# A change to a kernel

A Trainium2 kernel in raw Bass for eight cores. Each change is traced through the code before it is run; then its result is given, and at the end why.

## The inputs

From the reference program:

~~~python
D_MODEL = 1024
BATCH = 8
SEQ = 2048
DEPTH = 1
DEC_BATCH = 128
DEC_SEQ = 8
PAST_LEN = 16384
PAGE_SIZE = 128
D_A = D_MODEL
D_B = D_MODEL
K_A = 3
K_B = 31
PLE_DIM = 256
EPS = 1e-6
LN_EPS = 1e-5
SPLITS = [D_A, 2 * D_A, 3 * D_A, 4 * D_A,
          4 * D_A + D_B, 4 * D_A + 2 * D_B, 4 * D_A + 3 * D_B,
          4 * D_A + 3 * D_B + D_MODEL]
D_IN = 4 * D_A + 3 * D_B + 2 * D_MODEL
kernel_name = "hybrid_shortconv_conformer_conv_decoder_step"
def setup_inputs(seed: int = 0) -> dict:
    key = jax.random.key(seed)
    ks = jax.random.split(key, 24)
    f32 = jnp.float32
    def nrm(k, shape, scale):
        return jax.random.normal(k, shape, f32) * scale
    return {
        "x_prompt": nrm(ks[0], (BATCH, SEQ, D_MODEL), 1.0),
        "x_sample": nrm(ks[1], (DEC_BATCH, DEC_SEQ, D_MODEL), 1.0),
        "state_conv_a": nrm(ks[2], (DEPTH, DEC_BATCH, K_A - 1, D_A), 1.0),
        "state_conv_b": nrm(ks[3], (DEPTH, DEC_BATCH, K_B - 1, D_B), 0.5),
        "p_prompt": nrm(ks[4], (DEPTH, BATCH, SEQ, PLE_DIM), 1.0),
        "p_sample": nrm(ks[5], (DEPTH, DEC_BATCH, DEC_SEQ, PLE_DIM), 1.0),
        "g_mix": 1.0 + nrm(ks[6], (DEPTH, D_MODEL), 0.02),
        "w_in": nrm(ks[7], (DEPTH, D_MODEL, D_IN), D_MODEL ** -0.5),
        "w_conv_a": nrm(ks[8], (DEPTH, K_A, D_A), K_A ** -0.5),
        "w_out_a": nrm(ks[9], (DEPTH, D_A, D_MODEL), D_A ** -0.5),
        "w_conv_b": nrm(ks[10], (DEPTH, K_B, D_B), K_B ** -0.5),
        "b_conv_b": nrm(ks[11], (DEPTH, D_B), 0.02),
        "ln_g": 1.0 + nrm(ks[12], (DEPTH, D_B), 0.02),
        "ln_b": nrm(ks[13], (DEPTH, D_B), 0.02),
        "w_out_b": nrm(ks[14], (DEPTH, D_B, D_MODEL), D_B ** -0.5),
        "w_o": nrm(ks[15], (DEPTH, D_MODEL, D_MODEL), D_MODEL ** -0.5),
        "w_pe": nrm(ks[16], (DEPTH, PLE_DIM, D_MODEL), PLE_DIM ** -0.5),
        "g_ple": 1.0 + nrm(ks[17], (DEPTH, D_MODEL), 0.02),
        "w_pg": nrm(ks[18], (DEPTH, D_MODEL, D_MODEL), D_MODEL ** -0.5),
        "g_final": 1.0 + nrm(ks[19], (D_MODEL,), 0.02),
    }
~~~

## The kernel

This version passes the check below. Parts that the changes do not touch are left out, as marked.

~~~python
import collections
import contextlib
import numpy as np
import concourse.bass as bass
import concourse.mybir as mybir
from concourse.bass_utils import run_bass_kernel_spmd
F32 = mybir.dt.float32
BF16 = mybir.dt.bfloat16
AF = mybir.ActivationFunctionType
ALU = mybir.AluOpType
D = 1024
NCH = 8
EPS = 1e-6
LN_EPS = 1e-5
NTOK = 2176
NP = 1024
NS = 128
TM = NP + NS
NPH = 16
NCOL = 64
W = 2 + NCOL
NRING = 12
NXS = 5
V_GMIX, V_GPLE, V_B2, V_LNG, V_LNB, V_WCA, V_WB = 0, 8, 16, 24, 32, 40, 64
NV = 128
BLOCKS = [
    dict(row0=0, t0=0, ns=0, nt=8, g0=0),
    dict(row0=1024, t0=1024, ns=NS, nt=9, g0=8),
]
def token_rows():
    rows = []
    for b in BLOCKS:
        for ph in range(NPH):
            rows += [b["t0"] + NPH * i + ph for i in range(NCOL)]
    rows += list(range(2048, NTOK))
    return np.array(rows)
def unit_order():
    units = []
    for b in range(len(BLOCKS)):
        o = [("bg", 0), ("bv", 0), ("bg", 1), ("bv", 1)]
        for j in range(NCH):
            o += [("ah", j), ("ac", j), ("az", j), ("ab", j)]
            if j + 2 < NCH:
                o += [("bg", j + 2), ("bv", j + 2)]
        o += [("ga", 0), ("zb", 0), ("zb", 1), ("oa", 0), ("ga", 1), ("oa", 1), ("zb", 2), ("ga", 2), ("oa", 2)]
        o += [("zb", j) for j in range(3, NCH)]
        for j in range(NCH):
            if j >= 3:
                o += [("ga", j), ("oa", j)]
            o += [("gb", j), ("ob", j)]
        units += [(b, kind, j) for kind, j in o]
    return units
UNITS = unit_order()
NU = len(UNITS) // len(BLOCKS)
UPOS = {u: t for t, u in enumerate(UNITS)}
WCOL = dict(bg=5, bv=4, ah=2, ac=1, az=3, ab=0, ga=7, zb=6, gb=8)
NSLOT = [3, 2]
NBANK = [2, 3]
def bank_of(b, kind, j):
    t = UPOS[b, kind, j] - b * NU
    return (t % NSLOT[b]) * NBANK[b]
HEAD_BANK = {("bg", 0): (2, 4), ("bv", 0): (3, 5), ("bg", 1): (0, 6), ("bv", 1): (1, 7)}
def unit_count(b, kind, j):
    return 8 * b + j + 1 + (2 if kind in ("bg", "bv") else 0)
CLOSING = [("gb", 0), ("gb", 1), ("gb", 2)] + [(k, j) for j in range(3, NCH) for k in ("ga", "gb")]
# ... lines 66 to 78 stand in the diff
def pair_table(order, last):
    ring = [6, 0, 4, 2]
    cut = len(order) - len(last)
    at = {u: ring[i % 4] for i, u in enumerate(order[:cut])}
    for u, i in zip(order[cut:], last):
        at[u] = ring[(cut + i) % 4]
    return at
PAIR_AT = [pair_table(PAIRS[0], (0, 1, 3, 0, 2)), pair_table(PAIRS[1], ())]
def pair_of(b, kind, t):
    return PAIR_AT[b][kind, t]
def pair_before(b, kind, t):
    p = PAIRS[b].index((kind, t))
    same = [u for u in PAIRS[b][:p] if PAIR_AT[b][u] == PAIR_AT[b][kind, t]]
    return same[-1] if same else None
FIRST = [[0, 1], []]
NEXT = [[[t + 2] if t < 5 else [7, 8] if t == 5 else [] for t in range(8)], [[] for _ in range(9)]]
def x_order():
    o = []
    for b, blk in enumerate(BLOCKS):
        o += [("next", n) for n in FIRST[b]]
        o.append(("own", blk["g0"]))
        for t in range(blk["nt"]):
            if t + 1 < blk["nt"] and not (b == 0 and t == 6):
                o.append(("own", blk["g0"] + t + 1))
            if b == 0 and t == 5:
                o += [("next", 7), ("own", 7), ("next", 8)]
            else:
                o += [("next", n) for n in NEXT[b][t]]
    return o
XORDER = x_order()
XPOS = {u: i for i, u in enumerate(XORDER)}
NX0 = BLOCKS[0]["nt"] + BLOCKS[1]["nt"]
def turn_counts():
    n, out = [0, 0, 0], {}
    for b, blk in enumerate(BLOCKS):
        for t in range(2, blk["nt"]):
            n[t % 3] += 1
            out[b, t] = n[t % 3]
    return out
TURNS = turn_counts()
def stores_before(b, t):
    return t // 3 + ([3, 3, 2][t % 3] if b == 1 else 0)
XBF = {(b, t): 8 * b + t + 1 for b in range(2) for t in range(8)}
def square_order():
    o = [("h", t) for t in range(8)]
    for b, blk in enumerate(BLOCKS):
        g0, nt = blk["g0"], blk["nt"]
        o += [("n", n) for n in FIRST[b]]
        if b == 0:
            for t in range(5):
                o += [("a", t), ("n", t + 2)] + ([("b", t - 1)] if t > 0 else [])
            o += [("a", 5), ("n", 7), ("b", 4), ("n", 8), ("a", 6), ("a", 7), ("b", 5), ("b", 6), ("b", 7)]
            continue
        for t in range(nt):
            o.append(("a", g0 + t))
            if t > 0:
                o.append(("b", g0 + t - 1))
        o.append(("b", g0 + nt - 1))
    return o + [("b", 17)]
SQUARES = square_order()
SQPOS = {k: i for i, k in enumerate(SQUARES)}
COL_HEAD, COL_A, COL_B, COL_N = 0, 8, 25, 43
COUNTERS = (
    ["bg", "bv", "ah", "ac", "az", "ab", "ga", "oa", "zb", "gb", "ob"]
    + ["turned", "conv", "convs", "lnsum", "proj", "turn", "emb", "gate"]
# ... lines 144 to 162 left out
    def wait_ge(self, sem, value):
        if self.passed.get(sem.name, 0) < value:
            self.e.wait_ge(sem, value)
            self.passed[sem.name] = value
def build_program():
    nc = bass.Bass("TRN2", target_bir_lowering=False)
    def din(name, shape):
        return nc.dram_tensor(name, shape, F32, kind="ExternalInput").ap()
    def dout(name, shape):
        return nc.dram_tensor(name, shape, F32, kind="ExternalOutput").ap()
# ... lines 173 to 192 left out
    with contextlib.ExitStack() as st:
        def sb(name, shape, dt):
            return st.enter_context(nc.sbuf_tensor("t_" + name, shape, dt))
        class Region:
# ... lines 197 to 199 left out
            def at(self, lo, n, dt):
# ... lines 201 to 218 left out
        ring = [sb(f"ring{i}", [128, D], BF16) for i in range(NRING)]
        YA = Region("ya", NCH * TM * 2)
        yaT = YA.b.rearrange("p (k n) -> p k n", k=NCH)
        gfin = YA.at(0, D, F32)
        gmixb = YA.at(4096, D, F32)
        pT = YA.at(8192, 2 * TM, BF16).rearrange("p (q n) -> p q n", q=2)
        CB = Region("c", NCH * TM * 4)
        cbuf = CB.f.rearrange("p (k n) -> p k n", k=NCH)
        ybT = CB.at(0, NCH * TM, BF16).rearrange("p (k n) -> p k n", k=NCH)
        mT = CB.at(NCH * TM * 2, NCH * TM, BF16).rearrange("p (k n) -> p k n", k=NCH)
        ybuf = [CB.at(o, D, F32) for o in (0, 4096, 12288)]
        RB = NCOL * W * 2
        WR = Region("wr", 36864)
        wcv = [WR.at(4096 * i, 2 * D, BF16) for i in range(2)]
        RS = [WR.at(8192 + 2048 * i, D, BF16) for i in range(2)]
        tt = [WR.at(12288 + 32 * W * i, 16 * W, BF16).rearrange("p (r w) -> p r w", w=W) for i in range(2)]
        o = 12288 + 64 * W
        R = [WR.at(o + RB * i, RB // 2, BF16) for i in range(2)]
        Zs = WR.at(o + 2 * RB, 768, F32)
        wo_t = [WR.at(2048 * k, D, BF16) for k in range(NCH)]
        wpg_t = [WR.at(16384 + 2048 * k, D, BF16) for k in range(NCH)]
        wpe_t = [WR.at(32768 + 2048 * k, D, BF16) for k in range(2)]
        TA = Region("ta", 3 * TM * 4)
        tas = [TA.at(TM * 4 * i, TM, F32) for i in range(3)]
        u2T = [TA.at(2048 * i, D, BF16).rearrange("p (k t) -> p k t", k=NCH) for i in range(3)]
        junk = TA.at(6144, D, BF16)
        sprod = TA.at(8192, 8 * NS, F32)
        TP = Region("tmp", 6 * TM * 4)
        tmp = [TP.at(TM * 4 * i, TM, F32) for i in range(6)]
        t_gate, t_h, t_z, t_tap, t_Z, t_sq = tmp
        identf = t_Z[:, 0:128]
        Abuf = [TP.at(TM * 4 * i, D, F32) for i in range(3)]
        Bbuf = [TP.at(TM * 4 * (3 + i), D, F32) for i in range(3)]
        SX = 128 + NP + 32 + NS
        XV = Region("xv", 2 * SX * 4 + 3 * 2048)
        sext = [XV.at(SX * 4 * i, SX, F32) for i in range(2)]
        vt = [XV.at(2 * SX * 4 + 2048 * i, D, BF16) for i in range(2)]
        Zv = XV.at(2 * SX * 4 + 4096, D, BF16)
        xs = [XV.at(4096 * i, D, F32) for i in range(4)] + [CB.at(8192, D, F32)]
        AC = Region("acc", 2 * TM * 4)
        accs = AC.at(0, TM, F32)
        accq = AC.at(TM * 4, TM, F32)
        xb = [AC.at(2048 * i, D, BF16) for i in range(2)]
        xn = [AC.at(4096 + 2048 * i, D, BF16) for i in range(2)]
        xh = [AC.at(2048 * i, D, BF16) for i in range(4)]
        ps = st.enter_context(nc.psum_tensor("ps", [128, 8, 512], F32))
        psb = ps.bitcast(BF16)
        psf = ps.rearrange("p b n -> p (b n)")
# ... lines 267 to 271 left out
        pair_out = dict(A=s.hres, T=s.u2c, pe=s.emul, pg=s.gtanh)
# ... lines 273 to 275 left out
        s_wo = [s.wo0, s.wo1, s.wo2, s.wo3, s.wo4, s.wo5, s.wo6, s.wo7]
# ... lines 277 to 307 left out
        def tensor_program(e):
            pe = Engine(e)
            def mm(out, lhsT, rhs, start, stop, pos=None):
                if pos is None:
                    return e.matmul(out, lhsT=lhsT, rhs=rhs, start=start, stop=stop, skip_group_check=True)
                return e.matmul(out, lhsT=lhsT, rhs=rhs, start=start, stop=stop, tile_position=pos,
                                skip_group_check=True)
            def slot_free(t):
# ... lines 316 to 319 left out
                elif t - n >= NSLOT[b]:
                    ob, okind, oj = UNITS[t - NSLOT[b]]
                    pe.wait_ge(unit_out[okind], unit_count(ob, okind, oj))
                elif b == 1:
                    for kind, i in PAIRS[0][-5:]:
                        p = pair_of(0, kind, i)
                        if p < 6 and (p in (0, 2) if t == n else p in (2, 4)):
                            pe.wait_ge(pair_out[kind], i + 1)
            def weights(t):
                pe.wait_ge(s_w[t % NRING], 16 * (t // NRING + 1))
                return ring[t % NRING]
            def columns(b):
                return [(0, 512), (512, 1024)] + ([(1024, TM)] if BLOCKS[b]["ns"] else [])
            def from_u(b, kind, j):
# ... lines 334 to 336 left out
                for lo, hi in columns(b):
# ... lines 338 to 342 left out
                    for k in range(NCH):
                        i = mm(pf(b, kind, j, lo, hi), w[:, 128 * k:128 * k + 128], uT[:, k, lo:hi], k == 0, k == 7)
                i.then_inc(unit_done[kind], 1)
            def from_y(b, kind, j):
# ... lines 347 to 349 left out
                for k in range(NCH):
                    pe.wait_ge(s.ya if kind == "oa" else s.yb, 8 * b + k + 1)
                    src = yaT if kind == "oa" else ybT
                    for lo, hi in columns(b):
                        i = mm(pf(b, kind, j, lo, hi), w[:, 128 * k:128 * k + 128], src[:, k, lo:hi], k == 0, k == 7)
                i.then_inc(unit_done[kind], 1)
            def conv(b, j):
# ... lines 357 to 362 left out
                elif j > 0:
# ... lines 364 to 370 left out
                for r in range(16):
                    for q in range(4):
                        g = 16 * q + r
                        i = mm(psf[32 * q:32 * q + 32, 3072 + 64 * r:3072 + 64 * r + 64],
                               wcv[v][0:96, 32 * g:32 * g + 32], R[v][0:96, g * W:g * W + NCOL], True, True, (0, 32 * q))
                i.then_inc(s.conv, 1)
            def conv_s(j):
# ... lines 378 to 380 left out
                for r in range(16):
                    for q in range(4):
                        g = 16 * q + r
                        i = mm(psf[32 * q:32 * q + 32, 3072 + 32 * r:3072 + 32 * r + 32],
# ... lines 385 to 388 left out
            def head():
                pe.wait_ge(s.zero, 1)
                def fill(n):
                    for _ in range(n):
                        mm(ps[:, 1, :], Zv[:, 0:128], Zv[:, 0:512], True, True)
# ... lines 394 to 399 left out
                    for k in range(NCH):
                        i = e.transpose(out=psb[:, 6 + t % 2, 128 * k:128 * k + 128],
                                        in_=xh[t % 4][:, 128 * k:128 * k + 128], identity=idb[:])
                    i.then_inc(s.turned, 1)
                def part(u, lo, hi):
                    b_, kind, j = UNITS[u]
                    bank = HEAD_BANK[kind, j][lo // 512]
                    w = weights(u)
                    pe.wait_ge(s.ut, hi // 128)
                    for k in range(NCH):
                        i = mm(ps[:, bank, lo % 512:lo % 512 + hi - lo], w[:, 128 * k:128 * k + 128], uT[:, k, lo:hi],
                               k == 0, k == 7)
                    return i
                for t in range(5):
                    turn(t)
                    fill(6)
                turn(5)
                fill(2)
                part(0, 0, 512).then_inc(s.bg, 1)
                turn(6)
                part(1, 0, 512).then_inc(s.bv, 1)
                turn(7)
                part(0, 512, 768)
                part(1, 512, 768)
                part(0, 768, 1024).then_inc(s.bg, 1)
                part(1, 768, 1024).then_inc(s.bv, 1)
                part(2, 0, 512).then_inc(s.bg, 1)
                part(2, 512, 1024).then_inc(s.bg, 1)
                part(3, 0, 512).then_inc(s.bv, 1)
                part(3, 512, 1024).then_inc(s.bv, 1)
            def norm_sums(b):
                TQ = (NP + BLOCKS[b]["ns"]) // 4
                pe.wait_ge(s.csum, 8 * b + 8)
                pe.wait_ge(s.csumsq, 7 * b + 7)
                for q in range(4):
                    for bank, src in ((6, accs), (7, accq)):
                        i = mm(ps[32 * q:32 * q + 32, bank, 0:TQ], onesq[:], src[:, TQ * q:TQ * q + TQ], True, True,
                               (0, 32 * q))
                i.then_inc(s.lnsum, 1)
            def pair_free(b, kind, t):
                before = pair_before(b, kind, t)
                if before is not None:
                    okind, ot = before
                    if okind == "T":
                        pe.wait_ge(s.u2c, 2 * b + 2)
                    else:
                        pe.wait_ge(pair_out[okind], BLOCKS[b]["g0"] + ot + 1)
            def proj(b, t):
                pair_free(b, "A", t)
                p = pair_of(b, "A", t)
                for k in range(NCH):
                    pe.wait_ge(s.m, 8 * b + k + 1)
                    pe.wait_ge(s_wo[k], 16 * (b + 1))
                    for h in range(2):
# ... lines 454 to 459 stand in the diff
                pe.wait_ge(s.pt, 16 * (b + 1))
                for q in range(2):
                    pe.wait_ge(s_we[q], 16 * (b + 1))
                    for h in range(2):
                        i = mm(ps[:, p + h, :], pT[:, q, 128 * t:128 * t + 128], wpe_t[q][:, 512 * h:512 * h + 512],
                               q == 0, q == 1)
                i.then_inc(s.emb, 1)
            def gate(b, t):
                pair_free(b, "pg", t)
                p = pair_of(b, "pg", t)
                if t < 2:
                    pe.wait_ge(s.u2c, 2 * b + t + 1)
                else:
                    pe.wait_ge(s_u2d[t % 3], 16 * TURNS[b, t])
                closing = b == 1 and t == 8
                order = [(k, h) for h in range(2) for k in range(NCH)] if closing else \
                    [(k, h) for k in range(NCH) for h in range(2)]
                for k, h in order:
                    pe.wait_ge(s.wscaled, 8 * b + k + 1)
                    i = mm(ps[:, p + h, :], u2T[t % 3][:, k, :], wpg_t[k][:, 512 * h:512 * h + 512], k == 0, k == 7)
                    if closing and k == 7:
                        i.then_inc(s.gate, 1)
                if not closing:
                    i.then_inc(s.gate, 1)
            def turn_tile(b, t):
                pe.wait_ge(s.xbf, XBF[b, t])
                for k in range(NCH):
                    i = e.transpose(out=psb[:, pair_of(b, "T", 0) + t, 128 * k:128 * k + 128],
                                    in_=xb[t][:, 128 * k:128 * k + 128], identity=idb[:])
                i.then_inc(s.turn, 1)
            for b, blk in enumerate(BLOCKS):
                if b == 0:
                    head()
                else:
                    for j in range(2):
                        from_u(b, "bg", j)
                        from_u(b, "bv", j)
                for j in range(NCH):
                    from_u(b, "ah", j)
                    if b == 0 and j == 1:
                        conv(b, 0)
                    elif 1 < j < 7 or b == 1 and j > 0:
                        conv(b, j)
                    from_u(b, "ac", j)
                    if b == 1 and j == 7:
                        conv_s(7)
                    elif j == 7:
                        conv(b, 7)
                    from_u(b, "az", j)
                    if (b, j) in ((1, 0), (0, 1)):
                        conv(b, j)
                    elif b == 1 and j < 7:
                        conv_s(j)
                    from_u(b, "ab", j)
                    if j + 2 < NCH:
                        from_u(b, "bg", j + 2)
                        if b == 1 and j == 0:
                            conv_s(0)
                        from_u(b, "bv", j + 2)
                for kind, j in (u[1:] for u in UNITS[b * NU + 6 * NCH:(b + 1) * NU]):
                    if kind in ("oa", "ob"):
                        from_y(b, kind, j)
                    else:
                        from_u(b, kind, j)
# ... lines 524 to 544 stand in the diff
                ac.wait_ge(s.squared, SQPOS[kind, i])
                e.activation(out=dst[:, 0:n], in_=src, func=AF.Square, scale=0.0625 if kind == "a" else 0.03125,
                             accum_out=ssq[:, col:col + 1]).then_inc(s.squared, 1)
            def head_tanh(j, h):
                n = 2 * j + h + 1
                ac.wait_ge(s.bg, n)
                dst = t_gate if j == 0 else t_sq
                bank = HEAD_BANK["bg", j][h]
                e.activation(out=dst[:, 512 * h:512 * h + 512], in_=ps[:, bank, :], func=AF.Tanh,
                             scale=0.5).then_inc(s.e_bg, 1)
            def glu_tanh(b, j):
                c, T = 8 * b + j, NP + BLOCKS[b]["ns"]
                ac.wait_ge(s.bg, c + 3)
                if b == 1 and j == 0:
                    ac.wait_ge(s.eadd, 7)
                ac.wait_ge(s.e_bv, c + 2)
                e.activation(out=t_gate[:, 0:T], in_=pf(b, "bg", j, 0, T), func=AF.Tanh, scale=0.5).then_inc(s.e_bg, 1)
            def conv_halo(b, j):
                c, v = 8 * b + j, j % 2
                if b == 0:
                    ac.wait_ge(s.tt, c + 1)
                    e.copy(out=halo_t[:, j, :, :], in_=tt[v][:, :, 64:66]).then_inc(s.vkept, 1)
                else:
                    ac.wait_ge(s.vkept, j + 1)
                    if j >= 2:
                        ac.wait_ge(s_rr[v], 192 * (c // 2))
                    else:
                        ac.wait_ge(s.proj if j == 0 else s.gate, 8)
                    e.copy(out=tt[v][:, :, 0:2], in_=halo_t[:, j, :, :]).then_inc(s.vhalo, 1)
            def sample_history(j):
                v = j % 2
                ac.wait_ge(s_vh[v], 16 * (j // 2 + 1))
                e.activation(out=RS[v][0:96, :], in_=RS[v][0:96, :], func=AF.Copy, scale=2.0).then_inc(s.vhist, 1)
            def square_conv(b, j):
                c, T = 8 * b + j, NP + BLOCKS[b]["ns"]
                ac.wait_ge(s.t2, c + 1)
                if b == 1:
                    ac.wait_ge(s.csamp, j + 1)
                if j == 0:
                    dst = accq
                    if b == 0:
                        ac.wait_ge(s.ut, 8)
                    else:
                        ac.wait_ge(s.xnn, 9)
                        ac.wait_ge(s.und0, 16 * 5)
                        ac.wait_ge(s.und1, 16 * 4)
                else:
                    dst = t_sq
                    ac.wait_ge(s.csumsq, 7 * b + j - 1)
                    ac.wait_ge(s.e_bv, 4)
                    if b == 1:
                        ac.wait_ge(s.yout, 8)
                e.activation(out=dst[:, 0:T], in_=cbuf[:, j, 0:T], func=AF.Square, bias=vcol(V_B2, j)).then_inc(s.csq, 1)
            def short_in(b, j):
# ... lines 599 to 617 left out
            def short_shift(b, j):
                c, F = 8 * b + j, sext[j % 2]
                tail = F[:, 128 + 14 * 64:1152].rearrange("p (r n) -> p r n", r=2)
                ac.wait_ge(s.sext, c + 1)
                e.copy(out=F[:, 0:128].rearrange("p (r n) -> p r n", r=2)[:, :, 1:64],
                       in_=tail[:, :, 0:63]).then_inc(s.slast, 1)
                if b == 0:
                    ac.wait_ge(s.shalo, c + 1)
                    e.copy(out=halo_s[:, j, :].unsqueeze(2), in_=tail[:, :, 63:64]).then_inc(s.skept, 1)
                else:
                    e.copy(out=skeep[:, j, 0:2].unsqueeze(2), in_=tail[:, :, 63:64])
# ... lines 629 to 637 left out
            def merge_gate(b, kind, j):
# ... lines 639 to 646 left out
                else:
# ... lines 648 to 651 left out
                    elif p < 4:
# ... lines 653 to 658 left out
            def norm_gate(b, j):
# ... lines 660 to 663 left out
                elif j < 3:
# ... lines 665 to 676 left out
            def rows_bf16(b, t):
                g = BLOCKS[b]["g0"] + t
                ac.wait_ge(s.hres, g + 1)
                if t in (2, 3):
                    ac.wait_ge(s.turn, 2 * b + t - 1)
                elif t > 3:
                    ac.wait_ge(s_u2d[(t - 2) % 3], 16 * TURNS[b, t - 2])
                e.copy(out=xb[t % 2], in_=Abuf[t % 3]).then_inc(s.xbf, 1)
            def gate_tanh(b, t, h=None):
                g, p = BLOCKS[b]["g0"] + t, pair_of(b, "pg", t)
# ... lines 687 to 695 left out
            def next_squares(n, ahead=False):
                k, there = x_slot("next", n)
                ac.wait_ge(s_xs[k], there)
                square_rows("n", n, xs[k], COL_N + n, dst=xb[1] if ahead else junk)
# ... lines 700 to 715 left out
            for b, blk in enumerate(BLOCKS):
                nt, g0 = blk["nt"], blk["g0"]
                if b == 1:
                    glu_tanh(b, 0)
                    conv_halo(b, 0)
                    glu_tanh(b, 1)
                    conv_halo(b, 1)
                    sample_history(0)
                for j in range(NCH):
                    short_in(b, j)
                    if b == 0 and j < 2:
                        conv_halo(b, j)
                    elif b == 0 and j + 1 < NCH:
                        conv_halo(b, j)
                    if b == 0 and j == 1:
                        square_conv(b, 0)
                    if b == 0 and 1 < j < 7:
                        square_conv(b, j)
                    short_shift(b, j)
                    short_gate(b, j)
                    if b == 0 and j in (1, 7):
                        square_conv(b, j)
                    if b == 1 and j > 0:
                        square_conv(b, j)
                    if j + 2 < NCH:
                        glu_tanh(b, j + 2)
                        if b == 1:
                            if j == 0:
                                square_conv(b, 0)
                            conv_halo(b, j + 2)
                    if b == 1 and j + 1 < NCH:
                        sample_history(j + 1)
                    if b == 0 and j == 6:
                        conv_halo(b, 7)
                merge_gate(b, "ga", 0)
                norm_gate(b, 0)
                norm_gate(b, 1)
                merge_gate(b, "ga", 1)
                norm_silu(b, 0)
                norm_gate(b, 2)
                norm_silu(b, 1)
                merge_gate(b, "ga", 2)
                norm_silu(b, 2)
                for j in range(3, NCH):
                    norm_gate(b, j)
                    norm_silu(b, j)
                for j in range(NCH):
                    if j >= 3:
                        merge_gate(b, "ga", j)
                    merge_gate(b, "gb", j)
                    if j >= 4:
                        scale_gate_rows(b, 2 * j - 8)
                        scale_gate_rows(b, 2 * j - 7)
                for n in FIRST[b]:
                    next_squares(n, True)
                def row_squares(t):
                    ac.wait_ge(s.eadd, g0 + t + 1)
                    square_rows("b", g0 + t, Bbuf[t % 3], COL_B + g0 + t)
# ... lines 774 to 788 stand in the diff
                    next_squares(7)
                    rows_bf16(b, 6)
                    row_squares(4)
                    next_squares(8)
                    rows_bf16(b, 7)
                    gate_tanh(b, 5)
                    own_squares(6)
                    own_squares(7)
                    gate_tanh(b, 6)
                    row_squares(5)
                    gate_tanh(b, 7)
                    row_squares(6)
                    row_squares(7)
                    continue
                for t in range(nt):
                    if t > 0:
                        gate_tanh(b, t - 1)
# ... lines 806 to 812 stand in the diff
                        gate_tanh(b, t, 1)
                    if t > 0:
                        row_squares(t - 1)
                t = nt - 1
                if b == 1:
                    row_root(g0 + t - 1)
                    for h in range(2):
                        ac.wait_ge(s.eadd, g0 + nt + h)
                        square_rows("b", g0 + t + h, Bbuf[t % 3][:, 512 * h:512 * h + 512], COL_B + g0 + t + h, 512)
                    row_root(g0 + t)
                    ac.wait_ge(s.yout, g0 + nt + 1)
                    e.dma_start(out=y_d[NTOK - 128:NTOK, 512:1024], in_=ybuf[t % 3][:, 512:1024]).then_inc(s.yh1, 16)
        def vector_program(e):
            dv = Engine(e)
            def head_value(j, h):
                n = 2 * j + h + 1
                dv.wait_ge(s.bv, n)
                dv.wait_ge(s.e_bg, n)
                src = t_gate if j == 0 else t_sq
                lo, hi = 512 * h, 512 * h + 512
                e.scalar_tensor_tensor(out=vt[j][:, lo:hi], in0=src[:, lo:hi], scalar=1.0,
                                       in1=ps[:, HEAD_BANK["bv", j][h], :], op0=ALU.add, op1=ALU.mult).then_inc(s.e_bv, 1)
            def glu_value(b, j):
                c, v, T = 8 * b + j, j % 2, NP + BLOCKS[b]["ns"]
                dv.wait_ge(s.e_bg, c + 3)
                dv.wait_ge(s.bv, c + 3)
                dv.wait_ge(s.zv, c - 1)
                if b == 1 and j < 2:
                    dv.wait_ge(s.hres, 8)
                    dv.wait_ge(s.xnn, 9)
                val = pf(b, "bv", j, 0, T)
                i = e.scalar_tensor_tensor(out=vt[v][:, :], in0=t_gate[:, 0:NP], scalar=1.0, in1=val[:, 0:NP],
                                           op0=ALU.add, op1=ALU.mult)
                if b == 1:
                    if j >= 2:
                        dv.wait_ge(s.vks, j - 1)
                        dv.wait_ge(s.stap, 8 * (j - 1))
                    e.scalar_tensor_tensor(
                        out=vkeep[v][:, 0:32].rearrange("p (h c) -> p h c", c=2),
                        in0=phases(t_gate[:, 0:NP])[:, :, 62:64], scalar=1.0, in1=phases(val[:, 0:NP])[:, :, 62:64],
                        op0=ALU.add, op1=ALU.mult)
                    i = e.scalar_tensor_tensor(out=vkeep[v][:, 32:160], in0=t_gate[:, NP:T], scalar=1.0,
                                               in1=val[:, NP:T], op0=ALU.add, op1=ALU.mult)
                i.then_inc(s.e_bv, 1)
            def by_phases(b, j):
                c, v = 8 * b + j, j % 2
                dv.wait_ge(s.e_bv, 2 * c + 2 if c < 2 else c + 3)
                if c > 0:
                    dv.wait_ge(s.tt, c)
                vin = vt[v].rearrange("p (h b n) -> p b h n", h=NPH, b=2)
                zout = Zv.rearrange("p (b r h c) -> p b h r c", b=2, r=16, h=NPH)
                for n in range(2):
                    i = e.transpose(out=zout[:, n], in_=vin[:, n])
                i.then_inc(s.zv, 1)
# ... lines 867 to 871 left out
                if b == 1 and j < 2:
                    dv.wait_ge(s.proj if j == 0 else s.gate, 8)
# ... lines 874 to 893 left out
            def taps(b, j, ks):
# ... lines 895 to 898 left out
                for k in ks:
# ... lines 900 to 903 left out
                    elif c > 0:
# ... lines 905 to 931 left out
            def conv_turn(b, j):
                c = 8 * b + j
                dv.wait_ge(s.t1, c + 1)
                if b == 1:
                    dv.wait_ge(s.proj, 8)
# ... lines 937 to 973 left out
            def norm_factors(b):
# ... lines 975 to 981 left out
                e.transpose(out=sums, in_=ps[:, 6, 0:TQ])
                e.transpose(out=sqs, in_=ps[:, 7, 0:TQ]).then_inc(s.lnv, 1)
# ... lines 984 to 999 left out
            def merged(b, kind, j):
# ... lines 1001 to 1017 left out
                e.tensor_tensor(out=mT[:, j, 0:T], in0=tas[j % 3][:, 0:T], in1=g[:, 0:T],
# ... lines 1019 to 1035 left out
            def last_rows_bf16():
                g, p = 16, pair_of(1, "A", 8)
                k, there = x_slot("own", g)
                dv.wait_ge(s.proj, g + 1)
                dv.wait_ge(s_xs[k], there)
                dv.wait_ge(s_u2d[6 % 3], 16 * TURNS[1, 6])
                e.scalar_tensor_tensor(out=halves(xb[0]), in0=ps[:, p:p + 2, :], scalar=0.5, in1=halves(xs[k]),
                                       op0=ALU.mult, op1=ALU.add).then_inc(s.xlast, 1)
            def tile_turned(b, t):
                dv.wait_ge(s.turn, 2 * b + t + 1)
                e.tensor_copy(out=u2T[t], in_=psb[:, pair_of(b, "T", 0) + t, :].rearrange("p (k t) -> p k t", t=128)
                              ).then_inc(s.u2c, 1)
            def residual(b, t):
                g, p = BLOCKS[b]["g0"] + t, pair_of(b, "A", t)
                k, there = x_slot("own", g)
                dv.wait_ge(s.proj, g + 1)
                dv.wait_ge(s_xs[k], there)
                if t >= 3:
                    dv.wait_ge(s.xbf, g - 2)
                    dv.wait_ge(s.squared, SQPOS["a", g - 3] + 1)
                    dv.wait_ge(s.eadd, g - 2)
                e.scalar_tensor_tensor(out=halves(Abuf[t % 3]), in0=ps[:, p:p + 2, :], scalar=0.5, in1=halves(xs[k]),
                                       op0=ALU.mult, op1=ALU.add).then_inc(s.hres, 1)
            def gated(b, t, h=None):
                g, p = BLOCKS[b]["g0"] + t, pair_of(b, "pe", t)
                B = Bbuf[t % 3]
# ... lines 1062 to 1067 left out
            def embedded(b, t, h=None):
                g = BLOCKS[b]["g0"] + t
                A, B = Abuf[t % 3], Bbuf[t % 3]
                lo, hi = (0, D) if h is None else (512 * h, 512 * h + 512)
                dv.wait_ge(s.emul, g + 1 + (h or 0))
                e.scalar_tensor_tensor(out=B[:, lo:hi], in0=B[:, lo:hi], scalar=0.5, in1=A[:, lo:hi], op0=ALU.mult,
# ... lines 1074 to 1090 left out
            def next_rows(n):
                k, there = x_slot("next", n)
                dv.wait_ge(s.nrs, n + 1)
                dv.wait_ge(s.gmix, 16)
                dv.wait_ge(s_xs[k], there)
                if n >= 2:
                    dv.wait_ge(s_und[n % 2], 16 * (n // 2))
                else:
                    dv.wait_ge(s.nadd, 8)
                e.scalar_tensor_tensor(out=xn[n % 2], in0=xs[k], scalar=rsd[:, COL_N + n:COL_N + n + 1], in1=gmixb,
                                       op0=ALU.mult, op1=ALU.mult).then_inc(s.xnn, 1)
# ... lines 1102 to 1139 left out
            for b, blk in enumerate(BLOCKS):
                nt, g0 = blk["nt"], blk["g0"]
# ... lines 1142 to 1144 left out
                        by_phases(b, j)
                for j in range(NCH):
                    if b == 1 and j > 0 or 1 < j < 7:
                        conv_out(b, j)
                        conv_turn(b, j)
                    elif j == 1:
                        conv_out(b, 0)
                        conv_turn(b, 0)
                    short_in(b, j)
                    if b == 0 and j == 7:
                        conv_out(b, j)
                        conv_turn(b, j)
                    if b == 1 and j == 7:
                        sample_conv_out(7)
                    taps(b, j, [0, 1])
                    if b == 1 and j == 7:
                        norm_sums(b, 7)
                    if b == 0 and j > 0:
                        norm_sums(b, j - (j == 1))
                    if (b, j) in ((1, 0), (0, 1)):
                        conv_out(b, j)
                        conv_turn(b, j)
                    elif b == 1 and j < 7:
                        sample_conv_out(j)
                    taps(b, j, [2])
                    short_gate(b, j)
                    short_out(b, j)
                    if b == 0 and j == 1:
                        norm_sums(b, 1)
                    if b == 1 and j == 0:
                        sample_conv_out(0)
                        norm_sums(b, 0)
                    if b == 1 and 0 < j < 7:
                        norm_sums(b, j)
                    if j + 2 < NCH:
                        glu_value(b, j + 2)
                        by_phases(b, j + 2)
                norm_factors(b)
                merged(b, "oa", 0)
                norm(b, 0)
                norm(b, 1)
                if b == 1:
                    merged(b, "oa", 1)
                norm_out(b, 0)
                if b == 0:
                    merged(b, "oa", 1)
                norm(b, 2)
                norm_out(b, 1)
                merged(b, "oa", 2)
                for j in range(2, NCH):
                    if j + 1 < NCH:
                        norm(b, j + 1)
                    norm_out(b, j)
                for j in range(NCH):
# ... lines 1199 to 1217 stand in the diff
                    gated(b, 4)
                    residual(b, 6)
                    embedded(b, 4)
                    next_rows(7)
                    residual(b, 7)
                    out_rows(b, 4)
                    next_rows(8)
                    gated(b, 5)
                    embedded(b, 5)
                    gated(b, 6)
                    embedded(b, 6)
                    out_rows(b, 5)
                    gated(b, 7)
                    embedded(b, 7)
                    out_rows(b, 6)
                    out_rows(b, 7)
# ... lines 1234 to 1242 stand in the diff
                        residual(b, t + 1)
                    out_rows(b, t - 1)
                gated(b, nt - 2)
                embedded(b, nt - 2)
                t = nt - 1
                if b == 1:
                    for h in range(2):
                        gated(b, t, h)
                        embedded(b, t, h)
                    row_reciprocal(g0 + t - 1)
                    out_rows(b, t - 1)
                    c0 = COL_B + g0 + t
                    dv.wait_ge(s.squared, SQPOS["b", g0 + nt] + 1)
                    e.tensor_tensor(out=ssq[:, c0:c0 + 1], in0=ssq[:, c0:c0 + 1], in1=ssq[:, c0 + 1:c0 + 2],
                                    op=ALU.add).then_inc(s.zero, 1)
                    row_reciprocal(g0 + t)
                    out_rows(b, t, 0)
                    out_rows(b, t, 1)
        def gpsimd_program(e):
            po = Engine(e)
            def weight(t):
                if t >= len(UNITS):
                    return
                if t >= NRING:
                    b, kind, j = UNITS[t - NRING]
                    po.wait_ge(unit_done[kind], unit_count(b, kind, j))
                e.dma_start(out=ring[t % NRING][:, :], in_=w_src(t)).then_inc(s_w[t % NRING], 16)
            made = [0]
            def inv_root(kind, i, col, out_sem):
                po.wait_ge(s.squared, SQPOS[kind, i] + 1)
                e.tensor_scalar(out=ssq[:, col:col + 1], in0=ssq[:, col:col + 1],
                                scalar1=4.0 * EPS if kind == "a" else EPS, scalar2=None,
                                op0=ALU.add).then_inc(s.msq, 1)
                made[0] += 1
                po.wait_ge(s.msq, made[0])
                e.tensor_tensor(out=rsd[:, col:col + 1], in0=ssq[:, col:col + 1], in1=mhalf[:, 0:1],
                                op=ALU.pow).then_inc(out_sem, 1)
            def conv_weight(b, j):
                c, v = 8 * b + j, j % 2
                if j >= 2:
                    po.wait_ge(s.conv, c - 1)
                    if b == 1:
                        po.wait_ge(s.convs, j - 1)
                elif b == 1:
                    po.wait_ge(s.proj, 8)
                e.dma_start(out=wcv[v][0:96, :], in_=w_cv[j, :, :]).then_inc(s_cw[v], 16)
            def sample_history(j):
                v = j % 2
                if j >= 2:
                    po.wait_ge(s.convs, j - 1)
                else:
                    po.wait_ge(s.proj, 8)
                e.dma_start(out=RS[v][0:96, :], in_=sb_d[j, :, :]).then_inc(s_vh[v], 16)
            def sample_taps(j):
# ... lines 1297 to 1321 left out
            def resident(b, n):
# ... lines 1323 to 1328 left out
                if n < 8:
                    e.dma_start(out=wo_t[n], in_=w_o[128 * n:128 * n + 128, :]).then_inc(s_wo[n], 16)
                elif n < 16:
# ... lines 1332 to 1348 left out
            for b, blk in enumerate(BLOCKS):
                nt, g0, n0 = blk["nt"], blk["g0"], b * NU
# ... lines 1351 to 1376 left out
                for n in FIRST[b]:
# ... lines 1378 to 1395 left out
                for t in range(nt):
                    inv_root("a", g0 + t, COL_A + g0 + t, s.ars)
                    if 0 < t and t + 1 < nt:
                        inv_root("b", g0 + t - 1, COL_B + g0 + t - 1, s.brs)
        def sync_program(e):
# ... lines 1401 to 1421 left out
            def shifted(b, j):
# ... lines 1423 to 1430 left out
                elif b == 1:
# ... lines 1432 to 1455 left out
            for b, blk in enumerate(BLOCKS):
                nt, g0 = blk["nt"], blk["g0"]
# ... lines 1458 to 1491 left out
                for n in FIRST[b]:
# ... lines 1493 to 1500 left out
                for t in range(nt):
                    if t + 1 < nt:
# ... lines 1503 to 1515 left out
                sp.wait_ge(s.yout, g0 + nt)
                if b == 0:
                    e.dma_start(out=y_d[rows(b, nt - 1), :], in_=ybuf[(nt - 1) % 3]).then_inc(s_yd[(nt - 1) % 3], 16)
                else:
                    e.dma_start(out=y_d[NTOK - 128:NTOK, 0:512], in_=ybuf[(nt - 1) % 3][:, 0:512]).then_inc(s.yh0, 16)
# ... lines 1521 to 1616 left out
~~~

## The check

Each version is built for the chip and then run in the instruction-level simulator with its race detector on. The run must end, and the outputs must be finite and agree with the reference within bounds. A version can fail by a data race, a semaphore race, a deadlock, NaN or inf, wrong values, a read of memory that it has not written, or a refusal by the build. The simulator fills memory that was never written with NaN and refuses most reads of bytes that still belong to an earlier tile. The race detector takes semaphore waits and drains, with what follows from them, as order. Queue order serves between TensorE's matmuls and transposes, except in the row-tile case below; on another engine it does not order a compute instruction's write after an earlier compute instruction's read, whatever the distance. It also counts as data races, when nothing orders them, two engines on one PSUM bank and 32-partition quadrant, reads included; two matmuls from different row tiles of one tiling mode into one bank and quadrant; and two Pool instructions in which different Q7 cores both read or both write the same 16 partitions, the cores being counted from each operand's start partition. A wait on an engine's compute instruction covers its earlier compute instructions. Most reads of SBUF or PSUM bytes last written under another tensor's name are refused, padding included.

## Change 1, to the kernel above

~~~diff
--- before.py
+++ after.py
@@ -66,13 +66,13 @@
 def closing_tmp(kind, j):
     return CLOSING.index((kind, j)) % 4
 def pair_order(nt, ahead):
-    o = [("A", 0), ("A", 1), ("T", 0)]
+    o = [("A", 0), ("A", 1), ("A", 2), ("T", 0)]
     for t in range(nt):
         o += [("pe", t)]
         if ahead and t + 3 == nt:
             o += [("A", nt - 1)]
         o += [("pg", t)]
-        if t + 2 < nt and not (ahead and t + 3 == nt):
+        if 0 < t and t + 2 < nt and not (ahead and t + 3 == nt):
             o += [("A", t + 2)]
     return o
 PAIRS = [pair_order(8, True), pair_order(9, False)]
@@ -454,6 +454,18 @@
                         i = mm(ps[:, p + h, :], mT[:, k, 128 * t:128 * t + 128], wo_t[k][:, 512 * h:512 * h + 512],
                                k == 0, k == 7)
                 i.then_inc(s.proj, 1)
+            def first_proj(b):
+                for ks in (range(NCH - 1), (NCH - 1,)):
+                    for t in range(2):
+                        p = pair_of(b, "A", t)
+                        for k in ks:
+                            pe.wait_ge(s.m, 8 * b + k + 1)
+                            pe.wait_ge(s_wo[k], 16 * (b + 1))
+                            for h in range(2):
+                                i = mm(ps[:, p + h, :], mT[:, k, 128 * t:128 * t + 128],
+                                       wo_t[k][:, 512 * h:512 * h + 512], k == 0, k == 7)
+                        if k == 7:
+                            i.then_inc(s.proj, 1)
             def embed(b, t):
                 pair_free(b, "pe", t)
                 p = pair_of(b, "pe", t)
@@ -524,21 +536,20 @@
                     if kind == "ga" and j == 0:
                         norm_sums(b)
                 pe.wait_ge(s.lnv, 6 * (b + 1))
-                proj(b, 0)
                 pe.wait_ge(s.e_oa, 8 * b + 8)
                 pe.wait_ge(s.e_gb, 8 * b + 8)
-                proj(b, 1)
+                first_proj(b)
                 pe.wait_ge(s.e_ob, 8 * b + 8)
+                proj(b, 2)
                 turn_tile(b, 0)
-                for kind, t in PAIRS[b][3:]:
+                turn_tile(b, 1)
+                for kind, t in PAIRS[b][4:]:
                     if kind == "A":
                         proj(b, t)
                     elif kind == "pe":
                         embed(b, t)
                     else:
                         gate(b, t)
-                        if t == 0:
-                            turn_tile(b, 1)
         def scalar_program(e):
             ac = Engine(e)
             def square_rows(kind, i, src, col, n=D, dst=junk):
@@ -774,15 +785,17 @@
                 def own_squares(t):
                     square_rows("a", g0 + t, Abuf[t % 3], COL_A + g0 + t)
                 rows_bf16(b, 0)
+                rows_bf16(b, 1)
                 if b == 0:
                     own_squares(0)
-                    rows_bf16(b, 1)
                     next_squares(2)
+                    rows_bf16(b, 2)
                     for t in range(1, 5):
                         gate_tanh(b, t - 1)
                         own_squares(t)
                         next_squares(t + 2)
-                        rows_bf16(b, t + 1)
+                        if t > 1:
+                            rows_bf16(b, t + 1)
                         row_squares(t - 1)
                     gate_tanh(b, 4)
                     own_squares(5)
@@ -806,7 +819,9 @@
                     if t + 1 == nt:
                         ac.wait_ge(s.hres, g0 + nt)
                     own_squares(t)
-                    if t + 2 < nt:
+                    if t == 0:
+                        rows_bf16(b, 2)
+                    elif 1 < t and t + 2 < nt:
                         rows_bf16(b, t + 1)
                     if t + 1 == nt:
                         gate_tanh(b, t, 0)
@@ -1199,19 +1214,19 @@
                     if j >= 3:
                         merged(b, "oa", j)
                     merged(b, "ob", j)
-                for n in FIRST[b][:1]:
+                for n in FIRST[b]:
                     next_rows(n)
                 residual(b, 0)
-                for n in FIRST[b][1:]:
-                    next_rows(n)
+                residual(b, 1)
                 tile_turned(b, 0)
-                residual(b, 1)
                 tile_turned(b, 1)
+                residual(b, 2)
                 if b == 0:
                     next_rows(2)
                     for t in range(1, 5):
                         gated(b, t - 1)
-                        residual(b, t + 1)
+                        if t > 1:
+                            residual(b, t + 1)
                         embedded(b, t - 1)
                         next_rows(t + 2)
                         out_rows(b, t - 1)
@@ -1234,9 +1249,9 @@
                     continue
                 for t in range(1, nt - 1):
                     gated(b, t - 1)
-                    if t + 2 < nt:
+                    if 1 < t and t + 2 < nt:
                         residual(b, t + 1)
-                    else:
+                    elif t > 1:
                         last_rows_bf16()
                     embedded(b, t - 1)
                     if t + 2 == nt:
~~~

### Trace

1. Hunks in order.
 - `pair_order`: A2 moves ahead of T0, so the PSUM pairs of the first six entries change.
 - `first_proj`: A0 and A1 are built together, k=0..6 for both and then k=7; touches `s.proj`.
 - TensorE main loop: waits regrouped, then `proj(b, 2)`, both `turn_tile`, and a tail from `PAIRS[b][4:]`.
 - ScalarE block 0 and block 1: `rows_bf16(b, 1)` and `rows_bf16(b, 2)` come earlier (`xb`, `s.xbf`).
 - VectorE head: both first `next_rows`, then residuals 0 and 1, both `tile_turned`, then residual 2.
 - VectorE block 1 loop: `residual(b, 2)` dropped from t=1.

2. Pair table. The new order is A0, A1, A2, T0, pe0, pg0, pe1, pg1, A3, and so on. With ring [6,0,4,2]: A0@6, A1@0, A2@4, T0@2, pe0@6, pg0@0, pe1@4, pg1@2, A3@6. Entry 6 (pe1) and all later ones keep their index, so the last five of block 0 and the `slot_free` loop over `PAIRS[0][-5:]` do not change. Block 0 has 25 entries as before; A7 still sits between pe5 and pg5. Block 1 still gets A8 after pg6.

3. Are the first banks free? In block 0 the last units are oa7 (t=69, bank 0), gb7 (t=70, bank 2) and ob7 (t=71, bank 4). In block 1 gb7 has banks 0-2 and ob7 banks 3-5.
 - A0@6 follows the `s.lnv` wait.
 - A1@0 follows `s.e_oa` and `s.e_gb` at 8b+8.
 - A2@4 and T0@2,3 follow `pe.wait_ge(s.e_ob, 8 * b + 8)`.
 Every old reader of these banks is covered in both blocks.

4. `first_proj`. The pass over k=0..6 ends with k=6, so `if k == 7` adds no increment. The second pass increments `s.proj` once for A0 and once for A1, in that order. The two open groups use banks 6,7 and 0,1. The Trainium skill says that a start clears written-bits only over its own bank and quadrants, so neither group clears the other's. Start occurs at k=0 only. `s.m` is awaited up to 8b+8, which comes from merged ob 7; that work needs no projection, so no cycle arises here.

5. Reuse inside the ring. pe0@6 has A0 before it and waits `s.hres` g0+1. pg0@0 waits for A1 (g0+2). pe1@4 waits for A2 (g0+3). pg1@2 has T before it and takes the `okind == "T"` branch, `s.u2c` at 2b+2. A3@6 waits `s.emul` g0+1. Both transposes write banks 2 and 3 while VectorE reads 6,7 or 0,1. `tile_turned(b, 0)` reads bank 2 while TensorE may write bank 3: different banks, so no collision.

6. `xb[1]` on ScalarE. `next_squares(n, True)` writes `xb[1]`. Formerly `own_squares(0)`, with its wait on `s.squared`, stood before `rows_bf16(b, 1)`; now it follows. Is the second write unordered? `rows_bf16` waits `s.hres`. The new VectorE order puts `next_rows(0)` and `next_rows(1)` before `residual(b, 0)`, and `next_rows(1)` waits `s.nrs` 2, which GpSimd raises after `s.squared` counts that square. Thus hres 1 already implies that both squares are done. `next_rows(1)` ahead of `residual(b, 1)`, as before the change, closes this.

7. `xb[0]` for tile 2. `rows_bf16(b, 2)` waits `s.turn` 2b+1, tile 0's transpose, before overwriting. Tile 3 waits 2b+2; tile 4 waits `s_u2d[2]`, tile 2's transfer. The `XBF` values need tiles 0, 1, 2, ... in issue order. Block 0 gives 0, 1, 2, then 3 at t=2. Block 1 gives 0, 1, 2 at t=0, 3 at t=2, and 7 at t=6. All eight occur once.

8. `Abuf[2]` earlier. `residual(b, 2)` writes `tmp[2]`, whose closing use is gb6 (index 10, 10%4=2), read by VectorE in `merged`. The residual waits `s.proj` g+1; TensorE had waited `s.m` 8b+8 by then, so that read is finished. Residual 0 over gb7's `tmp[0]` is closed the same way. Residual 5 still waits xbf, squared and eadd.

9. `next_rows(1)` earlier writes `xn[1]` over `accq`. The TensorE read of `accq` ended before `s.lnsum`, whose sums VectorE consumed in `norm_factors` long before. It also waits `s.nadd` 8. No new exposure.

10. Square order: own 0, next 2, own 1, next 3, row 0 is still what `SQUARES` lists, so the waits on exact positions hold. VectorE block 1: t=1 gives no residual, t=2..6 give 3..7, t=7 gives `last_rows_bf16` and then residual 8. Each residual occurs once; `s.hres` stays in order.

11. Deadlock over the x slots. `XORDER` starts next0, next1, own0, own1, next2, own2, next3. Residual 2 now precedes `next_rows(2)` on VectorE, whereas formerly it followed. If sync issued the transpose of next row 2, which needs `s.xnn` 3, before loading own 2, VectorE would wait for ever. Those sync lines are left out. The printed orders alone show no cycle: next2 and own2 are adjacent loads, and with five slots in turn own2 would reuse next0's, whose row is consumed before residual 0. ScalarE's `rows_bf16(b, 2)` comes after `next_squares(2)`, so `s.nrs` 3 does not depend on it. This point stays a residual risk.

12. TensorE against VectorE: proj 2 needs no VectorE result past `e_ob` and `s.m` 8b+8; turn 1 needs hres g0+2; pe1 needs residual 2, which precedes `gated(b, 0)`. The chain advances.

13. Weighing. No printed line shows a fault; bank waits follow the regenerated table. The riskiest new access is the write of `xb[1]` before `own_squares(0)`, closed by `for n in FIRST[b]: next_rows(n)` ahead of `residual(b, 0)`. The remaining doubt is the hidden sync order of step 11, which would give a deadlock. The forecast is a pass.

Verdict before the run: it passes the check (chance of passing: 66 in 100).

### Result

The version failed with a data race.

~~~text
PsumBankConflict: PSUM bank conflict (core 0): DVE READ(ps) and the earlier PE WRITE(ps) both use PSUM bank 0, partitions 0-31, and nothing orders them: the earlier instruction is PE instruction #2085 and engine DVE is only synchronized with PE instructions through #2066.
Prior Instruction I-2382 :  PE Matmult out=[dt.float32@ps_set:[[4096, 128], [1, 512]]] in=[dt.bfloat16@t_wr_set+2048:[[18432, 128], [1, 512]], dt.bfloat16@t_c_set+11648:[[18432, 128], [1, 128]]] start_tensor_calc=False stop_tensor_calc=False tile_size=(128, 128) tile_position=(0, 0) 
Current Instruction I-7835 : DVE TensorScalarPtr out=[dt.float32@t_tmp_set:[[6912, 128], [1, 1024]]] in=[dt.float32@t_tmp_set:[[6912, 128], [1, 1024]], 1, dt.float32@ps_set:[[4096, 128], [1, 1024]]] op0=AluOpType.add reverse0=False op1=AluOpType.mult reverse1=False apply_transpose=False is_tensor_scalar_addr=False is_scalar_tensor_tensor=True is_tensor_tensor_scan=False negate_second_output=False  update:S[s_e_ob]++1
~~~

## Trying a fix

VectorE's last `merged(0, "ob", 7)` reads banks 0 and 1 while PE writes A1 there. Offset 11648 is 9216 + 2*1152 + 128 and weight offset 2048 is `wo_t[2]`: k=2, tile 1. Step 3 miscounted: `NU` is 88, so block 0 has oa7 (t=85) at bank 2, gb7 (86) at 4 and ob7 (87) at 0. Formerly `proj(b, 0)` awaited `s.m` 8 before A1 began; `first_proj(b)` starts A1 with only k=0..6 awaited, ahead of the `s.e_ob` wait. A repair can give A1 a free pair. Pair 4, gb7's, is covered by `s.e_gb`, and A2, behind `s.e_ob`, can take 0. Waiting for `s.e_ob` earlier would discard the early pass. Block 1 has gb7 in 0-2 and ob7 in 3-5, so its table stands.

~~~diff
--- before.py
+++ after.py
@@ -85,4 +85,5 @@
     return at
 PAIR_AT = [pair_table(PAIRS[0], (0, 1, 3, 0, 2)), pair_table(PAIRS[1], ())]
+PAIR_AT[0]["A", 1], PAIR_AT[0]["A", 2] = 4, 0
 def pair_of(b, kind, t):
     return PAIR_AT[b][kind, t]
~~~

A1 then uses banks 4 and 5, whose gb7 read is awaited, and A2 writes 0 and 1 only after `s.e_ob` 8. `pair_before` follows the swap: pg0 waits for residual 2 and pe1 for residual 1, and both residuals precede `gated(b, 0)`, so no cycle appears. The last five pairs stay put. The left-out sync order, where own row 2 could wait behind the transpose of next row 2, remains the chief risk; a pass is more likely. Chance of passing: 79 in 100.

The patched version passed the check.

The run confirms that block 0's bank conflict is gone and that the left-out sync order causes no deadlock in the simulator; the patched version was not run on a chip. The patch cures the fault and keeps both early passes. It gives up some freedom: pg0 in block 0 now waits for residual 2 instead of residual 1. An `s.e_ob` wait only before A1, in block 0, would also serve. It would hold A1's pass over k=0..6 behind the read of ob7's banks but not discard it, as the try says, since that pass could still start before `s.m` 8.

## Why change 1 failed

The rule is the checker's: a TensorE write and a VectorE read of one PSUM bank and quadrant need an order between them. Before the change, the full `proj(b, 0)` gave it, because its wait on `s.m` 8 came before A1's first write. On a chip the Trainium skill's PSUM page makes the overlap an unarbitrated collision, and data not yet read could be overwritten.

The trace in hindsight. Step 3 went wrong: "In block 0 the last units are oa7 (t=69, bank 0), gb7 (t=70, bank 2) and ob7 (t=71, bank 4)." The units were not counted: eleven kinds times eight are 88 units, in runs of 48, 9, 5, 6 and 20. So "A1@0 follows `s.e_oa` and `s.e_gb` at 8b+8" names the wrong guard, and "Every old reader of these banks is covered in both blocks" is false for block 0. The block 1 banks were right, since an index that is 16 too small has the same remainder by 2. Step 1 also overstates the change of pairs: A0 and A1 keep pairs 6 and 0, and of the first six entries only A2, T0, pe0 and pg0 move.

Step 4 described the two passes and the wait on `s.m` up to 8b+8, but looked only for a cycle and an accumulation clash. It did not ask which earlier reader that wait had protected. Step 8's reliance on `s.m` 8 still holds, because residuals follow `s.proj`, which is raised only after that wait.

Step 13's "No printed line shows a fault" and its choice of riskiest access were therefore wrong. The printed `unit_order`, `bank_of` and `ring` lines were enough to find the fault. The deadlock that steps 11 and 13 left open did not occur in the run of the patched version.

To carry over. When a change starts an accumulation ahead of an operand wait, its own or that of an accumulation which used to come first, check whether that wait also guarded the output bank's earlier reader. Recount which unit held that bank in each block.
